# A change to a kernel

A Trainium2 kernel in raw Bass. Each change is traced through the code before it is run; then its result is given, and at the end why.

## The inputs

From the reference program:

~~~python
D_MODEL = 2048
BATCH = 1
SEQ = 256
DEPTH = 1
MLA_HEADS = 8
MLA_Q_RANK = 768
MLA_KV_RANK = 512
MLA_NOPE = 128
MLA_ROPE = 64
MLA_V = 128
ROPE_THETA = 10000.0
Q_BLOCK = 128
NSA_HEADS = 8
NSA_GROUPS = 2
NSA_HPG = NSA_HEADS // NSA_GROUPS
NSA_DK = 192
NSA_DV = 128
CMP_LEN = 32
CMP_STRIDE = 16
CMP_HIDDEN = 256
SLC_LEN = 64
SLC_TOPN = 16
WINDOW = 512
N_BRANCH = 3
NSA_Q_BLOCK = 64
REL_BUCKETS = 32
REL_MAX_DIST = 128
D_FF = 5632
EPS = 1e-6
MIX_WIDTH = MLA_HEADS * MLA_V + NSA_HEADS * NSA_DV
IN_SPLITS = (
    MLA_Q_RANK,
    MLA_KV_RANK,
    MLA_ROPE,
    NSA_HEADS * NSA_DK,
    N_BRANCH * NSA_GROUPS * NSA_DK,
    N_BRANCH * NSA_GROUPS * NSA_DV,
    NSA_HEADS * N_BRANCH,
)
D_IN = sum(IN_SPLITS)
kernel_name = 'hybrid_mla_nsa_macaron_adaln'
_drawn_inputs = setup_inputs
def setup_inputs(seed: int = 0) -> dict:
    key = jax.random.key(seed)
    keys = iter(jax.random.split(key, 40))
    L, D = DEPTH, D_MODEL
    def nrm(shape, s=1.0):
        return jax.random.normal(next(keys), shape, jnp.float32) * s
    def w(shape, fan_in, s=1.0):
        return nrm(shape, s * fan_in ** -0.5)
    def gain(shape):
        return 1.0 + nrm(shape, 0.02)
    return {
        'x': nrm((BATCH, SEQ, D)),
        'c': nrm((BATCH, D)),
        'w_ada': w((L, D, 9 * D), D, 0.5),
        'b_ada': nrm((L, 9 * D), 0.02),
        'norm_ffn1': gain((L, D)),
        'w1_gate': w((L, D, D_FF), D),
        'w1_up': w((L, D, D_FF), D),
        'w1_down': w((L, D_FF, D), D_FF),
        'norm_mix': gain((L, D)),
        'w_in': w((L, D, D_IN), D),
        'mla_q_norm': gain((L, MLA_Q_RANK)),
        'w_uq': w((L, MLA_Q_RANK, MLA_HEADS * (MLA_NOPE + MLA_ROPE)), MLA_Q_RANK),
        'mla_kv_norm': gain((L, MLA_KV_RANK)),
        'w_ukv': w((L, MLA_KV_RANK, MLA_HEADS * (MLA_NOPE + MLA_V)), MLA_KV_RANK),
        'pe_cmp_k': nrm((L, CMP_LEN, NSA_DK), 0.1),
        'w_cmp_k1': w((L, CMP_LEN * NSA_DK, CMP_HIDDEN), CMP_LEN * NSA_DK),
        'w_cmp_k2': w((L, CMP_HIDDEN, NSA_DK), CMP_HIDDEN),
        'pe_cmp_v': nrm((L, CMP_LEN, NSA_DV), 0.1),
        'w_cmp_v1': w((L, CMP_LEN * NSA_DV, CMP_HIDDEN), CMP_LEN * NSA_DV),
        'w_cmp_v2': w((L, CMP_HIDDEN, NSA_DV), CMP_HIDDEN),
        'rel_bias': nrm((REL_BUCKETS, NSA_HEADS), 0.1),
        'w_out': w((L, MIX_WIDTH, D), MIX_WIDTH),
        'norm_ffn2': gain((L, D)),
        'w2_gate': w((L, D, D_FF), D),
        'w2_up': w((L, D, D_FF), D),
        'w2_down': w((L, D_FF, D), D_FF),
        'norm_final': gain((D,)),
    }
def setup_inputs(seed=0):
    import zlib
    import numpy as np
    out = dict(_drawn_inputs(seed))
    spreads = {}
    factors = {'b_ada': 3.779,
     'norm_ffn1': 8.0,
     'norm_mix': 8.0,
     'mla_q_norm': 8.0,
     'mla_kv_norm': 8.0,
     'pe_cmp_k': 8.0,
     'w_cmp_k1': 3.644,
     'w_cmp_k2': 3.633,
     'pe_cmp_v': 40.092,
     'rel_bias': 24.502,
     'norm_ffn2': 23.001,
     'norm_final': 8.504}
    for name, (base, spread) in spreads.items():
        noise = np.random.default_rng([zlib.crc32(name.encode()), seed]).standard_normal(out[name].shape)
        drawn = base * np.exp(spread * noise) if base else spread * noise
        out[name] = __import__('jax').numpy.asarray(drawn.astype(out[name].dtype))
    for name, factor in factors.items():
        out[name] = (out[name] * factor).astype(out[name].dtype)
    return out
~~~

## The kernel

This version passes the check below. Parts that the changes do not touch are left out, as marked.

~~~python
from contextlib import ExitStack
import numpy as np
import concourse.bass as bass
from concourse import mybir
P = 128
F32 = mybir.dt.float32
F32R = mybir.dt.float32r
ALU = mybir.AluOpType
ACT = mybir.ActivationFunctionType
AX = mybir.AxisListType
D, SEQ, FF = 2048, 256, 5632
TT = SEQ // P
KD = D // P
KF = FF // P
CW = 512
Q_RANK, KV_RANK, ROPE, NOPE, VD = 768, 512, 64, 128, 128
HEADS = 8
DK = NOPE + ROPE
GROUPS, HPG = 2, 4
CMP_LEN, CMP_STRIDE, CMP_HID = 32, 16, 256
N_CMP = (SEQ - CMP_LEN) // CMP_STRIDE + 1
BUCKETS, MAX_DIST = 32, 128
EPS = 1e-6
# ... lines 24 to 26 left out
C_Q, C_KV, C_KR = 0, Q_RANK, Q_RANK + KV_RANK
C_NQ = C_KR + ROPE
C_NK = C_NQ + HEADS * DK
C_NV = C_NK + 3 * GROUPS * DK
C_NG = C_NV + 3 * GROUPS * VD
D_IN = C_NG + HEADS * 3
LAST_W = D_IN - (D_IN // CW) * CW
# ... lines 34 to 38 left out
STAGES = {"gu0": (FF // CW, KD), "dn0": (D // CW, KF // 2), "win": (D_IN // CW + 1, KD // 2),
          "uq": (HEADS * DK // CW, Q_RANK // P // 2), "ukv": (HEADS * 2 * P // CW, KV_RANK // P // 2),
          "wout": (D // CW, KD // 2), "gu1": (FF // CW, KD), "dn1": (D // CW, KF // 2)}
# ... lines 42 to 72 left out
    before, steps, uses, last, step = {}, {}, [0, 0], [None, None], 0
# ... lines 74 to 88 left out
class Unit:
    def __init__(self, stage, first, i=None, step=1, times=1):
        self.stage, self.first, self.i, self.step, self.times = stage, first, i, step, times
    def at(self, f):
        v = [f(self.first + r * self.step) for r in range(self.times)]
        if self.i is None or self.times == 1:
            return v[0]
        by = v[1] - v[0]
        assert all(b - a == by for a, b in zip(v, v[1:])), (self.stage, v)
        return self.i * by + v[0]
    def done(self, j):
        return self.at(lambda u: PANELS[self.stage, u, j][0] + 1)
    def slot(self, j):
        return PANELS[self.stage, self.first, j][3]
    def landed(self, j):
        return self.at(lambda u: 16 * PANELS[self.stage, u, j][1])
    def slot_free(self, j):
        if PANELS[self.stage, self.first, j][2] is None:
            return None
        return self.at(lambda u: PANELS[self.stage, u, j][2] + 1)
# ... lines 109 to 138 left out
def decoder_layer(nc, x, c, w_ada, b_ada, norm_ffn1, w1_gate, w1_up, w1_down, norm_mix, w_in,
# ... lines 140 to 154 left out
    out_t = out[0].rearrange("(t p) n -> p t n", p=P)
    with ExitStack() as ctx:
        def sb(name, shape, dt=F32, within=ctx):
            return within.enter_context(nc.sbuf_tensor(name, shape, dt))
        def sem(name):
            return ctx.enter_context(nc.semaphore(name))
        ident = sb("ident", [P, P])
        ones = sb("ones", [P, P])
        x_sb = sb("x_sb", [P, TT, D])
# ... lines 164 to 168 left out
        VROWS = {"ffn1": 0, "mix": 16, "ffn2": 32, "q": 48, "kv": 54, "c": 58}
# ... lines 170 to 173 left out
        stat = sb("stat", [P, 6, 4])
# ... lines 175 to 189 left out
        with ExitStack() as s:
            gate_b = sb("gate_b", [P, D], within=s)
            final_b = sb("final_b", [P, D], within=s)
# ... lines 193 to 215 left out
        with ExitStack() as s:
            proj = sb("proj", [P, TT, D_IN], within=s)
            q_mla = sb("q_mla", [P, TT, HEADS * DK], within=s)
            kT128 = sb("kT128", [P, 6, SEQ], within=s)
            kT64 = sb("kT64", [ROPE, 6, SEQ], within=s)
# ... lines 221 to 223 left out
            with ExitStack() as s2:
                kpe128 = sb("kpe128", [P, CMP_LEN, GROUPS * N_CMP], within=s2)
                kpe64 = sb("kpe64", [ROPE, CMP_LEN, GROUPS * N_CMP], within=s2)
                vpe = sb("vpe", [P, CMP_LEN, GROUPS * N_CMP], within=s2)
            kv_mla = sb("kv_mla", [P, TT, HEADS * 2 * P], within=s)
            with ExitStack() as s2:
# ... lines 230 to 232 left out
                peT = sb("peT", [P, 3, CMP_LEN], within=s2)
# ... lines 234 to 240 left out
        pe_sb = sb("pe_sb", [CMP_LEN, DK + VD])
        rstd_b = sb("rstd_b", [P, SEQ])
        x_sq = sb("x_sq", [P, TT, D // CW])
        cmp_p = norm_tmp
        o_nsa, o_mla = proj[:, :, 0:HEADS * VD], q_mla[:, :, 0:HEADS * VD]
        cmp_pT = kT128[:, 0:2, :]
        NSA = 2 * HEADS
        ps = ctx.enter_context(nc.psum_tensor("ps", [P, 8, CW], F32))
        T_BANK, ADA_BANK, MISC_BANK = 4, 6, 7
# ... lines 250 to 263 left out
        nrm = {n: {m: sem(f"{m}_{n}") for m in ("squares", "mean", "root", "xn_done", "turned", "tmp_done",
                                               "T_hi_done", "T_lo_done")}
               for n in ("ffn1", "mix", "ffn2", "mla", "o", "final")}
        gat = [{n: sem(f"{n}{f}") for n in ("diag_done", "gate_mm", "gate_b_done")} for f in range(3)]
        res = {n: {m: sem(f"{m}_{n}") for m in ("bank_read", "x_added")} for n in ("dn0", "wout", "dn1")}
        copied = {n: sem(f"copied_{n}") for n in ("win", "uq", "ukv")}
# ... lines 270 to 276 stand in the diff
                                 "cmp_turned", "cmp_copied", "cmp_pv", "cmp_o", "cmp_w_landed",
                                 "rope_landed")}
        final_done, final_b_landed, stored = sem("final_done"), sem("final_b_landed"), sem("stored")
        NORM_OF = {"gu0": "ffn1", "win": "mix", "gu1": "ffn2", "wout": "o"}
# ... lines 281 to 286 stand in the diff
        def shift_col(n, k):
            c = SHIFT_OF[n] * KD + k
            return mod_cols[:, c:c + 1]
        ada_by_pe = sem("ada_by_pe")
        def ada_use(q, p):
            return 2 * q + p // RING + 1 + (CMP_PANELS // RING if q >= LATE else 0)
        tile_done = sem("tile_done")
        TILE_BASE, n_units = {}, 0
        for stage in ("dn0", "win", "wout", "dn1"):
# ... lines 296 to 306 left out
        def _(sp):
            def load(U, j, src, width=CW):
                free = U.slot_free(j)
                if free is not None:
                    sp.wait_ge(lo_done, free)
                dst = raw[:, U.slot(j), :].rearrange("p (k n) -> p k n", k=2)[:, :, 0:width]
                sp.dma_start(dst, src).then_inc(raw_landed[U.slot(j)], 16)
            def columns(w, k, U, width=CW):
                return w[:, k:k + 2, bass.ds(U.at(lambda u: u * CW), width)]
            def load_ada(U, e, p):
                col = U.at(lambda u: ada_column(ADA_OF[U.stage, u][e][0]))
                q0, a = ADA_OF[U.stage, U.first][e]
                if p == 0:
                    if ADA_BEFORE[q0][1] is not None:
                        sp.wait_ge(acc_step, U.at(lambda u: ADA_BEFORE[ADA_OF[U.stage, u][e][0]][2]))
                    else:
                        sp.wait_ge(rows_set, 1)
                    sp.dma_start(b_row[0:1, a, :], b_ada[0:1, bass.ds(col * CW, CW)]).then_inc(b_landed[a], 16)
                if U.stage == "start":
                    r = U.first
                    if p % 2:
                        if U.first > 0 or p >= RING:
                            sp.wait_ge(ada_by_pe, r * 4 + (p - RING + 1) // 2)
                    elif U.first > 0 or p >= RING:
                        sp.wait_ge(acc_step, r * START_STEPS + (p - RING + 2 if p >= RING else p - RING + 1))
                elif q0 == LATE and p < RING:
                    sp.wait_ge(A["cw_used"], CMP_PANELS - RING + p + 1)
                elif U.stage == "gu0":
                    sp.wait_ge(acc_step, ada_steps(U, e, max(0, 2 * (p - RING + 1))))
                else:
                    sp.wait_ge(acc_step, ada_steps(U, e, 2 * (p - RING + 1)))
# ... lines 338 to 372 left out
            sp.wait_ge(copied["win"], 1)
            sp.dma_start(w2k[:, :, :], tiles(w_cmp_k2[0])).then_inc(A["cmp_w_landed"], 16)
            sp.dma_start(w2v[:, :, :], tiles(w_cmp_v2[0])).then_inc(A["cmp_w_landed"], 16)
# ... lines 376 to 381 left out
            for m in range(CMP_PANELS):
                l0 = m % 8 * 4
                if m < RING:
                    sp.wait_ge(acc_step, ADA_STEPS[LATE])
                else:
                    sp.wait_ge(A["cw_used"], m - RING + 1)
                rows, src = [(P, k1[0:P]), (ROPE, k1[P:DK]), (P, v1)][m // 8]
                sp.dma_start(ada_raw[0:rows, m % RING, :].rearrange("p (l n) -> p l n", l=4),
                             src[:, l0:l0 + 4, :]).then_inc(ada_landed[m % RING], 16)
                if m == RING:
                    sp.wait_ge(mm_done, Unit("win", STAGES["win"][0] - 1).done(KD // 2 - 1))
                    sp.dma_start(rope_sb[:, :, :, :], rope_c).then_inc(A["rope_landed"], 16)
                    sp.wait_ge(rev_stored, 16)
                    sp.dma_start(bias[:, :, :], bass.AP(tensor=bias_scratch, offset=P - 1,
                                                        ap=[[383, P], [P * 384, HEADS + 1], [1, SEQ]]))\
                        .then_inc(A["bias_landed"], 16)
            for i, (U, j, w) in enumerate(small[RING:]):
# ... lines 399 to 409 left out
            for U in units(sp, "wout", 1, STAGES["wout"][0]):
                load_unit(U, out_rows)
            load_unit(Unit("gu1", 0), gate_up(1))
            for a, b in ((1, 5), (5, STAGES["gu1"][0])):
                for U in units(sp, "gu1", a, b):
                    load_unit(U, gate_up(1))
            load_unit(Unit("dn1", 0), rows_of(down_w[1]))
            sp.wait_ge(gat[2]["gate_b_done"], 4)
            sp.dma_start(final_b[:, :], norm_final.rearrange("(a n) -> a n", a=1).broadcast_to([P, D]))\
# ... lines 419 to 430 stand in the diff
            pool.memset(ones[:, :], 1.0).then_inc(ones_set, 1)
            n_step = 0
            def rotate(t1, t2, cos, sin, tmp):
                nonlocal n_step
                for o, a, b in ((0, t1, cos), (1, t2, sin), (2, t1, sin), (3, t2, cos)):
                    pool.tensor_tensor(tmp[o], a, b, ALU.mult).then_inc(pool_step, 1)
# ... lines 437 to 442 left out
            def round_lo(n, r, T, k):
                pool.wait_ge(nrm[n]["T_hi_done"], r + 1)
                pool.tensor_tensor(T[1][:, k:k + 2, :].rearrange("p k n -> p (k n)"), norm_tmp[:, r % 2, :],
                                   T[0][:, k:k + 2, :].rearrange("p k n -> p (k n)").bitcast(F32), ALU.subtract)\
                    .then_inc(nrm[n]["T_lo_done"], 1)
            for r in range(KD // 2):
                round_lo("ffn1", r, (hT_hi, hT_lo), 2 * r)
            for r in range(5):
                round_lo("mla", r, cqT if r < 3 else ckvT, 2 * r if r < 3 else 2 * r - 6)
            half, hh = ROPE // 2, HEADS // 2
            pool.wait_ge(A["rope_landed"], 16)
            pool.wait_ge(mod_done, LATE)
            for t in range(TT):
                kr = proj[:, t, C_KR:C_KR + ROPE]
                rotate(kr[:, 0:half], kr[:, half:ROPE], rope_sb[:, t, 0, :], rope_sb[:, t, 1, :],
                       [rope_tmp[:, o, 0:half] for o in range(4)])
            pool.wait_ge(copied["uq"], 2 * STAGES["uq"][0])
# ... lines 460 to 466 left out
        def _(pe):
# ... lines 468 to 471 left out
            def panel(U, j, T, k, bank, first, last, width=CW, tile_ready=None):
# ... lines 473 to 475 left out
                for t in range(TT):
                    if tile_ready is not None:
                        tile_ready(t)
                    for kk in range(2):
                        mm = three(ps[:, bank + t, 0:width], T[0][:, k + kk, t * P:(t + 1) * P],
# ... lines 481 to 483 left out
                    if t == 0 and signal_tile:
                        mm.then_inc(tile_done, 1)
                mm.then_inc(mm_done, 1)
            def turn_ada(U, e):
                q = U.at(lambda u: ADA_OF[U.stage, u][e][0])
                a = ADA_OF[U.stage, U.first][e][1]
                pe.wait_ge(acc_step, ada_steps(U, e, START_STEPS if U.stage == "start" else KD))
                if not (U.stage == "start" and U.first == 0):
                    pe.wait_ge(mod_done, q)
                for b in range(4):
                    mm = pe.transpose(ps[:, ADA_BANK, b * P:(b + 1) * P], acc[:, a, b * P:(b + 1) * P], ident[:, :])
                mm.then_inc(acc_turned, 1)
            def start_ada(q, after):
                for p in (1, 3, 5, 7):
                    pe.wait_ge(ada_landed[p % RING], q * 32 + 16 * (p // RING + 1))
                    for kk in range(2):
                        k = 2 * p + kk
                        mm = pe.matmul(ps[0:1, ROW_BANK[q % 2], :], silu_c[:, k:k + 1],
# ... lines 502 to 505 left out
            def turn_norm(n, r, src):
# ... lines 507 to 513 left out
                for kk in range(2):
                    for t in range(TT):
                        dst = ps[:, T_BANK + r % nb, (kk * TT + t) * P:(kk * TT + t + 1) * P]
                        mm = pe.transpose(dst, src(2 * r + kk, t), ident[:, :])
# ... lines 518 to 520 left out
            def spread_rstd(n, bank):
                pe.wait_ge(nrm[n]["xn_done"], 1)
                for t in range(TT):
                    mm = pe.matmul(ps[:, bank, t * P:(t + 1) * P], ones[:, :], diag_r[:, t, :], start=True, stop=True)
# ... lines 525 to 580 left out
            pe.transpose(ps[:, MISC_BANK, 0:NV], v_rows[:, :], ident[0:NV, 0:NV]).then_inc(v_turned, 1)
# ... lines 582 to 584 left out
            def first_panel(j):
                if j % 2 == 0:
                    pe.wait_ge(nrm["ffn1"]["T_lo_done"], j // 2 + 1)
# ... lines 588 to 609 left out
            def first_rounds(n, src, added=None):
                for r in range(NBANKS[n]):
                    if added is not None:
                        pe.wait_ge(added, 2 * (r // 2) + 2)
                    turn_norm(n, r, src)
                    if r == 0 and n in RSTD_USE:
                        spread_rstd(n, MISC_BANK)
# ... lines 617 to 619 left out
            for U in units(pe, "dn0", 1, D // CW):
                down_unit(0, U)
            def project_in(U, width=CW):
                L = STAGES["win"][1]
                for j in range(L):
                    def tile_ready(t):
                        if j == 0 and U.first > 0:
                            pe.wait_ge(copied["win"], U.at(lambda u: 2 * (u - 1) + t + 1))
                        elif j == 0:
                            pe.wait_ge(res["dn0"]["bank_read"], 2 * (D // CW))
                    if U.first == 0:
                        rounds_ahead("mix", j)
                        pe.wait_ge(nrm["mix"]["T_lo_done"], j + 1)
                    panel(U, j, (hT_hi, hT_lo), 2 * j, 0, j == 0, j == L - 1, width, tile_ready)
                    if j == 0 and U.first > 0 and U.first % 2 == 0:
                        turn_ada(before(U), 0)
            pe.wait_ge(mod_done, ADA_OF["win", 1][0][0])
            first_rounds("mix", x_tile, res["dn0"]["x_added"])
# ... lines 638 to 661 stand in the diff
                                      proj[:, t, C_NV + g * VD:C_NV + (g + 1) * VD], ident[:, :])
            mm.then_inc(A["v_turned_c"], 1)
            pe.wait_ge(mod_done, LATE)
            for m in range(CMP_PANELS):
                which, l0 = m // 8, m % 8 * 4
                if m % 8 == 0:
                    pe.wait_ge(A["kpe_done"], (4, 8, 12)[which])
                pe.wait_ge(ada_landed[m % RING], 16 * (2 * LATE + m // RING + 1))
                blocks, rows = ((kpe128, P), (kpe64, ROPE), (vpe, P))[which]
                for l in range(4):
                    mm = pe.matmul(ps[0:GROUPS * N_CMP, 6 + which // 2, 0:CMP_HID], blocks[:, l0 + l, :],
                                   ada_raw[0:rows, m % RING, l * CMP_HID:(l + 1) * CMP_HID],
                                   start=m in (0, 16) and l == 0, stop=m in (15, 23) and l == 3)
                mm.then_inc(A["cw_used"], 1)
# ... lines 676 to 682 stand in the diff
            n = GROUPS * N_CMP
            def turn_hidden():
                pe.wait_ge(nrm["mla"]["tmp_done"], 5)
                pe.wait_ge(A["hid_done"], 2)
                for i in range(4):
                    mm = pe.transpose(ps[:, 4, i * 32:i * 32 + n], hid[:, i // 2, i % 2 * P:(i % 2 + 1) * P],
                                      ident[0:n, 0:n])
                mm.then_inc(A["hid_turned"], 1)
            def compressed_keys():
                pe.wait_ge(A["hidT_copied"], 1)
                pe.wait_ge(A["cmp_w_landed"], 32)
                for rows, c0 in ((P, 0), (ROPE, P)):
                    for i in range(2):
                        mm = pe.matmul(ps[0:rows, 5, c0 // 4:c0 // 4 + n], w2k[:, i, c0:c0 + rows], hidT[:, i, :],
                                       start=i == 0, stop=i == 1)
                mm.then_inc(A["kc_mm"], 1)
            def compressed_values():
                for g in range(GROUPS):
                    for h in range(HPG):
                        for i in range(2):
                            mm = pe.matmul(ps[32 * h:32 * h + N_CMP, 6 + g, h * VD:(h + 1) * VD],
                                           hidT[:, 2 + i, g * N_CMP:(g + 1) * N_CMP], w2v[:, i, :],
                                           start=i == 0, stop=i == 1)
                mm.then_inc(A["kc_mm"], 1)
            between_units = {("uq", 0): turn_hidden, ("uq", 1): compressed_keys, ("uq", 2): compressed_values}
            for stage, T, n0 in (("uq", cqT, 0), ("ukv", ckvT, 3)):
                for u in range(STAGES[stage][0]):
                    L = STAGES[stage][1]
                    b = 2 * ((u + (stage == "ukv")) % 2)
                    def tile_ready(t):
                        if u >= 2:
                            pe.wait_ge(copied[stage], 2 * (u - 2) + t + 1)
                        elif stage == "ukv":
                            pe.wait_ge(copied["uq"], 2 * (u + 1) + t + 1)
                        elif u == 1:
                            pe.wait_ge(A["kpe_done"], 12)
                    for j in range(L):
                        if u == 0:
                            pe.wait_ge(nrm["mla"]["T_lo_done"], n0 + j + 1)
                        panel(Unit(stage, u), j, T, 2 * j, b, j == 0, j == L - 1,
                              tile_ready=tile_ready if j == 0 else None)
                    if (stage, u) in between_units:
                        between_units[stage, u]()
            turn_ada(Unit("late", 0), 0)
            pe.wait_ge(pool_step, 6 * TT)
            pe.wait_ge(A["hidT_copied"], 1)
            for t in range(TT):
                mm = pe.transpose(ps[0:ROPE, T_BANK, t * P:(t + 1) * P], proj[:, t, C_KR:C_KR + ROPE], ident[:, :])
            mm.then_inc(A["kr_turned"], 1)
            pe.wait_ge(A["kc_copied"], 2)
            pe.wait_ge(A["vc_copied"], 2 * HPG)
            def turn_q(u):
# ... lines 735 to 743 left out
                if e == HEADS:
                    pe.wait_ge(A["cmp_read"], TT)
# ... lines 746 to 748 left out
                for t in range(TT):
                    cols = slice(t * P, (t + 1) * P)
                    cols2 = slice(SEQ + t * P, SEQ + (t + 1) * P)
                    if nsa:
                        q0 = C_NQ + h * DK
                        pe.transpose(ps[:, T_BANK, cols], proj[:, t, q0:q0 + NOPE], ident[:, :])
                        mm = pe.transpose(ps[0:ROPE, T_BANK, cols2], proj[:, t, q0 + NOPE:q0 + DK], ident[:, :])
                    else:
                        pe.transpose(ps[:, T_BANK, cols], q_mla[:, t, h * DK:h * DK + NOPE], ident[:, :])
                        pe.transpose(ps[:, T_BANK, cols2], kv_mla[:, t, h * 2 * P:h * 2 * P + P], ident[:, :])
                        mm = pe.transpose(ps[0:ROPE, T_BANK + 1, cols], q_mla[:, t, h * DK + NOPE:(h + 1) * DK],
                                          ident[:, :])
                mm.then_inc(A["q_turned"], 1)
            def score(u):
# ... lines 763 to 771 left out
                else:
                    pe.wait_ge(copied["ukv"], 2 * STAGES["ukv"][0])
                kx = (1 + u % 2) * GROUPS + h // HPG
                for t in range(TT):
                    w = (t + 1) * P
                    dst = ps[:, 2 + u % 2, t * P:t * P + w]
                    pe.matmul(dst, qkT[:, b, t * P:(t + 1) * P],
                              kT128[:, kx, 0:w] if nsa else qkT[:, b, SEQ:SEQ + w], start=True, stop=False)
                    mm = pe.matmul(dst, qrT[:, b, t * P:(t + 1) * P],
                                   kT64[:, kx, 0:w] if nsa else krT[:, 0:w], start=False, stop=True)
                mm.then_inc(A["scored"], 1)
                if nsa and u % 2 == 0:
                    g = h // HPG
                    for t in range(TT):
                        dst = ps[:, 5, t * SEQ + h * 32:t * SEQ + h * 32 + N_CMP]
                        pe.matmul(dst, qkT[:, b, t * P:(t + 1) * P], kc128[:, g * N_CMP:(g + 1) * N_CMP],
                                  start=True, stop=False)
                        mm = pe.matmul(dst, qrT[:, b, t * P:(t + 1) * P], kc64[:, g * N_CMP:(g + 1) * N_CMP],
                                       start=False, stop=True)
                    mm.then_inc(A["cmp_scored"], 1)
            def turn_p(u):
# ... lines 793 to 797 left out
                for b in range(3):
                    mm = pe.transpose(ps[:, 6 + u % 2, b * P:(b + 1) * P], probs[:, u % 2, b * P:(b + 1) * P],
                                      ident[:, :])
                mm.then_inc(A["p_turned"], 1)
            def times_v(u):
# ... lines 803 to 805 left out
                for t in range(TT):
                    for kt in range(t + 1):
# ... lines 808 to 812 left out
                        mm = pe.matmul(ps[:, u % 2, t * P:(t + 1) * P], probsT[:, u % 2, (t + kt) * P:(t + kt + 1) * P],
                                       v, start=kt == 0, stop=kt == t)
                mm.then_inc(A["pv_done"], 1)
            def turn_cmp():
                pe.wait_ge(A["qk_copied"], 2 * HEADS)
                pe.wait_ge(A["qr_copied"], HEADS)
                for t in range(TT):
                    pe.wait_ge(A["cmp_exped"], t + 1)
                    for g in range(GROUPS):
                        mm = pe.transpose(ps[:, T_BANK + t, g * P:(g + 1) * P], cmp_p[:, t, g * P:(g + 1) * P],
# ... lines 823 to 882 left out
        def _(act):
# ... lines 884 to 913 left out
            def round_hi(n, r, T, k):
# ... lines 915 to 920 left out
                if n == "ffn1":
                    for kk in range(2):
                        at = src[:, kk * SEQ:(kk + 1) * SEQ]
                        ins = act.activation(at, at, ACT.Identity, bias=shift_col(n, k + kk))
                    ins.then_inc(shifted, 1)
                    act.wait_ge(shifted, r + 1)
                if n in ("mix", "ffn2"):
                    for kk in range(2):
                        ins = act.activation(T[:, k + kk, :], src[:, kk * SEQ:(kk + 1) * SEQ], ACT.Identity,
                                             bias=shift_col(n, k + kk))
                else:
                    ins = act.activation(T[:, k:k + 2, :].rearrange("p k n -> p (k n)"), src, ACT.Copy)
# ... lines 933 to 999 left out
            copy_rstd("ffn1", T_BANK)
            for j in range(0, KD, 4):
# ... lines 1002 to 1005 left out
                if j == KD - 4:
# ... lines 1007 to 1015 left out
            for U in units(act, "dn0", 1, D // CW):
                down_unit(0, U)
            def project_in(U):
                for j in range(STAGES["win"][1]):
                    hi(U, j)
                    if j == 1:
                        copy_out("win", before(U), proj, 0)
            fresh_unit("mix", Unit("win", 0), 1, res["dn0"]["x_added"], Unit("dn0", D // CW - 1))
            for U in units(act, "win", 1, STAGES["win"][0] - 1, 2):
# ... lines 1025 to 1043 stand in the diff
            for i in range(2):
                act.wait_ge(A["cw_used"], (16, 24)[i])
                act.activation(hid[:, i, :], ps[0:GROUPS * N_CMP, 6 + i, 0:CMP_HID], ACT.Silu)\
                   .then_inc(A["hid_done"], 1)
            small_units = [("uq", u) for u in range(STAGES["uq"][0])] + [("ukv", u) for u in range(STAGES["ukv"][0])]
            def copy_small(i):
                stage, u = small_units[i]
                copy_out(stage, Unit(stage, u), q_mla if stage == "uq" else kv_mla, 2 * (i % 2))
            for i, (stage, u) in enumerate(small_units):
# ... lines 1053 to 1058 left out
            act.activation(krT[:, :], ps[0:ROPE, T_BANK, 0:SEQ], ACT.Copy).then_inc(A["kr_copied"], 1)
            def copy_q(u):
# ... lines 1061 to 1067 left out
                if nsa:
                    act.activation(qkT[:, e % 2, 0:SEQ], ps[:, T_BANK, 0:SEQ], ACT.Copy)
                    act.activation(qrT[:, e % 2, :], ps[0:ROPE, T_BANK, SEQ:2 * SEQ], ACT.Copy)\
                       .then_inc(A["qk_copied"], 1)
                else:
                    act.activation(qkT[:, e % 2, :], ps[:, T_BANK, :], ACT.Copy).then_inc(A["qk_copied"], 1)
            def exps(u):
                act.wait_ge(A["neg_done"], u + 1)
                for t in range(TT):
                    sl = slice(t * P, t * P + (t + 1) * P)
                    act.activation(probs[:, u % 2, sl], probs[:, u % 2, sl], ACT.Exp, bias=neg_max[:, u, t:t + 1],
                                   scale=SCALE, accum_out=row_sum[:, u, t:t + 1]).then_inc(A["exped"], 1)
            def copy_p(u):
# ... lines 1081 to 1083 left out
                act.activation(probsT[:, u % 2, :], ps[:, 6 + u % 2, 0:3 * P], ACT.Copy).then_inc(A["pT_copied"], 1)
            last = NSA + HEADS
            for s in range(last + 3):
# ... lines 1087 to 1095 left out
                if s == last:
                    for t in range(TT):
                        act.wait_ge(A["cmp_turned"], t + 1)
                        act.activation(cmp_pT[:, t, :], ps[:, T_BANK + t, 0:SEQ], ACT.Copy).then_inc(A["cmp_copied"], 1)
# ... lines 1100 to 1125 left out
        def _(dve):
            steps = 0
            def then_wait(ins):
                nonlocal steps
                steps += 1
                ins.then_inc(dve_step, 1)
                dve.wait_ge(dve_step, steps)
# ... lines 1133 to 1250 left out
            def gate_diag(f, c, seg):
                if c >= 2:
                    dve.wait_ge(gat[f]["gate_mm"], c - 1)
                for b in range(4):
                    col = seg * KD + 4 * c + b
                    ins = dve.tensor_scalar(norm_tmp[:, c % 2, b * P:(b + 1) * P], ident[:, :],
# ... lines 1257 to 1266 left out
            def first_features(i):
                cols = slice(4 * i, 4 * i + 4)
# ... lines 1269 to 1347 left out
            for U in units(dve, "dn0", 1, D // CW):
                down_unit(0, U)
            fresh_unit(Unit("win", 0), "mix", 4, 20, 1,
                       lambda: residual(Unit("dn0", D // CW - 1), gate_b))
            for U in units(dve, "win", 1, STAGES["win"][0] - 1, 2):
                for j in range(8):
                    lo(U, j)
                    ada_between(U, j)
                    if j == 3 and U.first % 2 == 0:
                        sum_ada(before(U), 0)
# ... lines 1358 to 1376 stand in the diff
                        blocks = src(g)[:, 16 * a:16 * a + 16 * N_CMP].rearrange("p (n b) -> p b n", b=16)
# ... lines 1378 to 1383 stand in the diff
                for t in range(TT):
                    at = proj[:, t, c0:c0 + w]
                    dve.tensor_scalar(at, at, stat[:, 5, 2 * i + t:2 * i + t + 1], None, ALU.mult)\
                       .then_inc(nrm["mla"]["xn_done"], 1)
            for j in range(STAGES["uq"][1]):
                lo(Unit("uq", 0), j)
            then_wait(dve.memset(v_cmp[:, :, :], 0.0))
            dve.wait_ge(A["gates_exp"], 1)
            then_wait(dve.tensor_scalar(gates[:, :, :], gates[:, :, :], 1.0, None, ALU.add))
            then_wait(dve.reciprocal(gates[:, :, :], gates[:, :, :]))
            for r in range(5):
                round_tmp("mla", r)
            n = GROUPS * N_CMP
# ... lines 1397 to 1400 left out
            def copy_keys():
                dve.wait_ge(A["kc_mm"], 1)
                dve.tensor_copy(kc128[:, :], ps[:, 5, 0:n]).then_inc(A["kc_copied"], 1)
                dve.tensor_copy(kc64[:, :], ps[0:ROPE, 5, 32:32 + n]).then_inc(A["kc_copied"], 1)
            def copy_values():
                dve.wait_ge(A["kc_mm"], 2)
                for g in range(GROUPS):
                    for h in range(HPG):
                        rows, cols = slice(32 * h, 32 * h + N_CMP), slice(h * VD, (h + 1) * VD)
                        dve.tensor_copy(v_cmp[rows, g, cols], ps[rows, 6 + g, cols]).then_inc(A["vc_copied"], 1)
# ... lines 1411 to 1420 left out
            def copy_qr(u):
                if u >= NSA:
# ... lines 1423 to 1425 left out
                    dve.tensor_copy(qrT[:, e % 2, :], ps[0:ROPE, T_BANK + 1, 0:SEQ]).then_inc(A["qr_copied"], 1)
            def maxima(u):
# ... lines 1428 to 1433 left out
                for t in range(TT):
                    sl = slice(t * P, t * P + (t + 1) * P)
# ... lines 1436 to 1439 left out
                dve.tensor_scalar(neg_max[:, u, :], row_max[:, u, :], -SCALE, None, ALU.mult).then_inc(A["neg_done"], 1)
            def outputs(u):
# ... lines 1442 to 1449 left out
                for t in range(TT):
                    dst, src = o[:, t, h * VD:(h + 1) * VD], ps[:, u % 2, t * P:(t + 1) * P]
                    if nsa and u % 2:
                        dve.wait_ge(A["o_done"], 2 * u)
                        ins = dve.scalar_tensor_tensor(dst, src, coef[:, u, t:t + 1], dst, ALU.mult, ALU.add)
                    else:
                        ins = dve.tensor_scalar(dst, src, coef[:, u, t:t + 1], None, ALU.mult)
# ... lines 1457 to 1475 left out
            def cmp_coef(t):
# ... lines 1477 to 1479 left out
                then_wait(dve.tensor_scalar(s, s, 1e-30, None, ALU.max))
                then_wait(dve.reciprocal(s, s))
                then_wait(dve.tensor_tensor(s, s, gates[:, t, :].rearrange("p (h b) -> p h b", b=3)[:, :, 0], ALU.mult))
            def cmp_outputs(t):
                for h in range(HEADS):
                    if h % HPG == 0:
                        dve.wait_ge(A["cmp_pv"], 2 * t + h // HPG + 1)
                    dst = o_nsa[:, t, h * VD:(h + 1) * VD]
# ... lines 1488 to 1525 left out
            for U in units(dve, "wout", 1, D // CW):
# ... lines 1527 to 1530 left out
            fresh_unit(Unit("gu1", 0), "ffn2", 7, LATE + 2, 2,
                       lambda: residual(Unit("wout", D // CW - 1), gate2))
            for a, b in ((1, 5), (5, FF // CW)):
                for U in units(dve, "gu1", a, b):
                    gate_up_unit(1, U)
            down_unit(1, Unit("dn1", 0))
            for U in units(dve, "dn1", 1, D // CW):
                down_unit(1, U)
# ... lines 1539 to 1549 stand in the diff
        "norm_final"]
_OUTS = [((1, SEQ, D), "float32")]
def kernel(**inputs):
    import numpy as _np
    import concourse.bacc as _bacc
    from concourse import mybir as _mybir
# ... lines 1556 to 1562 left out
    for i, (shape, dtype) in enumerate(_OUTS):
# ... lines 1564 to 1569 left out
~~~

## The check

Each version is built for the chip and then run in the instruction-level simulator with its race detector on. The run must end, and the outputs must be finite and agree with the reference within bounds. A version can fail by a data race, a semaphore race, a deadlock, NaN or inf, wrong values, a read of memory that it has not written, or a refusal by the build. The simulator fills memory that was never written with NaN and refuses most reads of bytes that still belong to an earlier tile.

## Change 1, to the kernel above

~~~diff
--- before.py
+++ after.py
@@ -270,7 +270,7 @@
         A = {n: sem(n) for n in ("bias_landed", "kr_turned", "kr_copied",
                                  "q_turned", "qk_copied", "qr_copied", "scored", "maxed", "neg_done", "exped",
                                  "p_turned", "pT_copied", "pv_done", "o_done",
-                                 "k_turned", "kT_copied", "v_turned_c", "pe_turned", "cmp_read",
+                                 "k_turned", "kT_copied", "kT64_copied", "v_turned_c", "pe_turned", "cmp_read",
                                  "kpe_done", "cw_used", "hid_done", "hid_turned", "hidT_copied",
                                  "kc_mm", "kc_copied", "vc_copied", "gates_exp",
                                  "gates_done", "cmp_scored", "cmp_ready", "cmp_exped",
@@ -281,6 +281,8 @@
         ada_after = {"gu0": 4, "dn0": 4, "win": 0, "gu1": 4}
         NBANKS = {"ffn1": 1, "mix": 3, "ffn2": 2, "mla": 2, "o": 3}
         ROW_BANK = (MISC_BANK, T_BANK + 1)
+        FINAL_PIECES = [(t, c) for t in range(TT) for c in range(D // CW)]
+        KEY_BANK = (T_BANK, 2, T_BANK)
         SHIFT_OF = {"ffn1": 0, "mix": 3, "ffn2": 6}
         RSTD_USE = {"ffn1": 1, "mix": 2, "ffn2": 3}
         rstd_mm, rstd_b_done, shifted = sem("rstd_mm"), sem("rstd_b_done"), sem("shifted")
@@ -419,12 +421,11 @@
                 .then_inc(final_b_landed, 16)
             for U in units(sp, "dn1", 1, STAGES["dn1"][0]):
                 load_unit(U, rows_of(down_w[1]))
-            for t in range(TT):
-                for h in range(2):
-                    sp.wait_ge(final_done, 2 * t + h + 1)
-                    sl = slice(h * D // 2, (h + 1) * D // 2)
-                    sp.dma_start(out_t[:, t, sl], x_sb[:, t, sl]).then_inc(stored, 16)
-            sp.wait_ge(stored, 16 * 2 * TT)
+            for i, (t, c) in enumerate(FINAL_PIECES):
+                sp.wait_ge(final_done, i + 1)
+                sl = slice(c * CW, (c + 1) * CW)
+                sp.dma_start(out_t[:, t, sl], x_sb[:, t, sl]).then_inc(stored, 16)
+            sp.wait_ge(stored, 16 * TT * (D // CW))
         @block.gpsimd
         def _(pool):
             pool.memset(b_row[:, :, :], 0.0).then_inc(rows_set, 1)
@@ -638,24 +639,27 @@
             project_in(Unit("win", 0))
             for U in units(pe, "win", 1, STAGES["win"][0] - 1, 2):
                 project_in(U)
-            project_in(Unit("win", STAGES["win"][0] - 1), LAST_W)
-            pe.wait_ge(copied["win"], 2 * (C_NV // CW + 1))
-            pe.wait_ge(nrm["mix"]["tmp_done"], KD // 2)
-            for r in range(3):
-                if r > 0:
-                    pe.wait_ge(A["kT_copied"], 2 * r)
+            def turn_keys(r):
                 for i in range(2):
                     for t in range(TT):
                         k0 = C_NK + (2 * r + i) * DK
                         cols = slice(i * SEQ + t * P, i * SEQ + (t + 1) * P)
-                        pe.transpose(ps[:, T_BANK, cols], proj[:, t, k0:k0 + P], ident[:, :])
-                        mm = pe.transpose(ps[0:ROPE, T_BANK + 1, cols], proj[:, t, k0 + P:k0 + DK], ident[:, :])
+                        pe.transpose(ps[:, KEY_BANK[r], cols], proj[:, t, k0:k0 + P], ident[:, :])
+                        mm = pe.transpose(ps[0:ROPE, KEY_BANK[r] + 1, cols], proj[:, t, k0 + P:k0 + DK], ident[:, :])
                 mm.then_inc(A["k_turned"], 1)
             id32 = ident[0:CMP_LEN, 0:CMP_LEN]
-            pe.transpose(ps[:, 3, 0:32], pe_sb[:, 0:P], id32)
-            pe.transpose(ps[0:ROPE, 3, 32:64], pe_sb[:, P:DK], id32)
-            pe.transpose(ps[:, 3, 64:96], pe_sb[:, DK:DK + VD], id32).then_inc(A["pe_turned"], 1)
-            pe.wait_ge(copied["win"], 2 * STAGES["win"][0])
+            pe.transpose(ps[:, MISC_BANK, 0:32], pe_sb[:, 0:P], id32)
+            pe.transpose(ps[0:ROPE, MISC_BANK, 32:64], pe_sb[:, P:DK], id32)
+            pe.transpose(ps[:, MISC_BANK, 64:96], pe_sb[:, DK:DK + VD], id32).then_inc(A["pe_turned"], 1)
+            pe.wait_ge(copied["win"], 2 * ((C_NV - 1) // CW + 1))
+            pe.wait_ge(nrm["mix"]["tmp_done"], KD // 2)
+            turn_keys(0)
+            turn_keys(1)
+            project_in(Unit("win", STAGES["win"][0] - 1), LAST_W)
+            pe.wait_ge(A["kT_copied"], 2)
+            pe.wait_ge(A["kT64_copied"], 2)
+            turn_keys(2)
+            pe.wait_ge(copied["win"], 2 * ((C_NV + GROUPS * VD - 1) // CW + 1))
             for g in range(GROUPS):
                 for t in range(TT):
                     mm = pe.transpose(ps[:, 2, g * SEQ + t * P:g * SEQ + (t + 1) * P],
@@ -676,7 +680,8 @@
                 if m % 3 == 2 and m >= 8 and m < 23:
                     r = (m - 8) // 3
                     if r == 0:
-                        pe.wait_ge(A["kT_copied"], 6)
+                        pe.wait_ge(A["kT_copied"], 3)
+                        pe.wait_ge(A["kT64_copied"], 3)
                         pe.wait_ge(nrm["mla"]["xn_done"], 4)
                     c0 = C_Q if r < 3 else C_KV - 6 * P
                     turn_norm("mla", r, lambda k, t: proj[:, t, c0 + k * P:c0 + (k + 1) * P])
@@ -1025,19 +1030,22 @@
                 project_in(U)
             last_in = Unit("win", STAGES["win"][0] - 1)
             project_in(last_in)
+            def copy_keys(r):
+                act.wait_ge(A["k_turned"], r + 1)
+                act.activation(kT128[:, 2 * r:2 * r + 2, :].rearrange("p k n -> p (k n)"), ps[:, KEY_BANK[r], :],
+                               ACT.Copy).then_inc(A["kT_copied"], 1)
+            copy_keys(0)
+            copy_keys(1)
+            for i, (c0, w) in enumerate(((C_Q, Q_RANK), (C_KV, KV_RANK))):
+                for t in range(TT):
+                    act.activation(q_mla[:, t, c0:c0 + w], proj[:, t, c0:c0 + w], ACT.Square,
+                                   accum_out=stat[:, 0, 2 * i + t:2 * i + t + 1]).then_inc(nrm["mla"]["squares"], 1)
             for j in range(STAGES["uq"][1]):
                 hi(Unit("uq", 0), j)
             copy_out("win", last_in, proj, 0, LAST_W)
-            for r in range(3):
-                act.wait_ge(A["k_turned"], r + 1)
-                act.activation(kT128[:, 2 * r:2 * r + 2, :].rearrange("p k n -> p (k n)"), ps[:, T_BANK, :],
-                               ACT.Copy).then_inc(A["kT_copied"], 1)
+            copy_keys(2)
             act.activation(gates[:, :, :], proj[:, :, C_NG:D_IN], ACT.Exp, scale=-1.0).then_inc(A["gates_exp"], 1)
             load_root_table()
-            for i, (c0, w) in enumerate(((C_Q, Q_RANK), (C_KV, KV_RANK))):
-                for t in range(TT):
-                    act.activation(q_mla[:, t, c0:c0 + w], proj[:, t, c0:c0 + w], ACT.Square,
-                                   accum_out=stat[:, 0, 2 * i + t:2 * i + t + 1]).then_inc(nrm["mla"]["squares"], 1)
             root("mla", 4)
             for r in range(5):
                 round_hi("mla", r, cqT[0] if r < 3 else ckvT[0], 2 * r if r < 3 else 2 * r - 6)
@@ -1358,19 +1366,11 @@
             U = Unit("win", STAGES["win"][0] - 1)
             for j in range(8):
                 lo(U, j)
-            for r in range(3):
+            def copy_rope_keys(r):
                 dve.wait_ge(A["k_turned"], r + 1)
-                dve.tensor_copy(kT64[:, 2 * r:2 * r + 2, :].rearrange("p k n -> p (k n)"), ps[0:ROPE, T_BANK + 1, :])\
-                   .then_inc(A["kT_copied"], 1)
-            dve.wait_ge(A["pe_turned"], 1)
-            for i, rows in enumerate((P, ROPE, P)):
-                ins = dve.tensor_copy(peT[0:rows, i, :], ps[0:rows, 3, 32 * i:32 * i + 32])
-            then_wait(ins)
-            dve.wait_ge(A["kT_copied"], 6)
-            for i, (rows, dst, src) in enumerate(((P, kpe128, lambda g: kT128[:, g, :]), (ROPE, kpe64, lambda g: kT64[:, g, :]),
-                                                  (P, vpe, lambda g: ps[:, 2, g * SEQ:(g + 1) * SEQ]))):
-                if i == 2:
-                    dve.wait_ge(A["v_turned_c"], 1)
+                dve.tensor_copy(kT64[:, 2 * r:2 * r + 2, :].rearrange("p k n -> p (k n)"), ps[0:ROPE, KEY_BANK[r] + 1, :])\
+                   .then_inc(A["kT64_copied"], 1)
+            def add_position(i, rows, dst, src):
                 for g in range(GROUPS):
                     for a in range(2):
                         ls = slice(16 * a, 16 * a + 16)
@@ -1378,6 +1378,19 @@
                         dve.tensor_tensor(dst[:, ls, g * N_CMP:(g + 1) * N_CMP], blocks,
                                           peT[0:rows, i, ls].unsqueeze(2).broadcast_to([rows, 16, N_CMP]), ALU.add)\
                            .then_inc(A["kpe_done"], 1)
+            copy_rope_keys(0)
+            copy_rope_keys(1)
+            dve.wait_ge(A["pe_turned"], 1)
+            for i, rows in enumerate((P, ROPE, P)):
+                ins = dve.tensor_copy(peT[0:rows, i, :], ps[0:rows, MISC_BANK, 32 * i:32 * i + 32])
+            then_wait(ins)
+            dve.wait_ge(A["kT_copied"], 1)
+            add_position(0, P, kpe128, lambda g: kT128[:, g, :])
+            dve.wait_ge(A["kT64_copied"], 1)
+            add_position(1, ROPE, kpe64, lambda g: kT64[:, g, :])
+            copy_rope_keys(2)
+            dve.wait_ge(A["v_turned_c"], 1)
+            add_position(2, P, vpe, lambda g: ps[:, 2, g * SEQ:(g + 1) * SEQ])
             dve.wait_ge(nrm["mla"]["squares"], 4)
             rstd("mla", [(0, TT, Q_RANK), (TT, 2 * TT, KV_RANK)])
             for i, (c0, w) in enumerate(((C_Q, Q_RANK), (C_KV, KV_RANK))):
@@ -1539,11 +1552,10 @@
             residual(Unit("dn1", D // CW - 1), gate_b)
             x_rstd("final")
             dve.wait_ge(final_b_landed, 16)
-            for t in range(TT):
-                for h in range(2):
-                    sl = slice(h * D // 2, (h + 1) * D // 2)
-                    dve.scalar_tensor_tensor(x_sb[:, t, sl], x_sb[:, t, sl], stat[:, 5, t:t + 1], final_b[:, sl],
-                                             ALU.mult, ALU.mult).then_inc(final_done, 1)
+            for t, c in FINAL_PIECES:
+                sl = slice(c * CW, (c + 1) * CW)
+                dve.scalar_tensor_tensor(x_sb[:, t, sl], x_sb[:, t, sl], stat[:, 5, t:t + 1], final_b[:, sl],
+                                         ALU.mult, ALU.mult).then_inc(final_done, 1)
 _INS = ["x", "c", "w_ada", "b_ada", "norm_ffn1", "w1_gate", "w1_up", "w1_down", "norm_mix", "w_in",
         "mla_q_norm", "w_uq", "mla_kv_norm", "w_ukv", "pe_cmp_k", "w_cmp_k1", "w_cmp_k2", "pe_cmp_v",
         "w_cmp_v1", "w_cmp_v2", "rel_bias", "w_out", "norm_ffn2", "w2_gate", "w2_up", "w2_down",
~~~

### Trace

1. Hunks in the diff's order.
 - Names: semaphore `kT64_copied` is added. `FINAL_PIECES` is 2 × 4 = 8 pairs. `KEY_BANK = (4, 2, 4)`.
 - SP: eight stores of 512 columns replace four of 1024, on `final_done` and `stored`.
 - PE: position transposes move from bank 3 to bank 7 and ahead of the waits. Key rounds 0 and 1 move before the last `win` unit, into banks 4/5 and 2/3. Round 2 and the values follow it. The wait for all of `copied["win"]` becomes a smaller one.
 - PE, compression loop: `kT_copied` 6 becomes `kT_copied` 3 plus `kT64_copied` 3.
 - ACT: key copies 0 and 1 and the four squares move before `hi(uq)`; copy 2 stays after the last `copy_out`.
 - - DVE: the rope-key copies are split, and position sums start after the copies of rounds 0 and 1, before round 2.
 - DVE end: eight final pieces.

2. Column counts. C_NK = 64 + 1280 + 1536 = 2880, C_NV = 4032, C_NG = 4800, D_IN = 4824. `win` has units 0 to 9, and unit 9 is 216 wide from column 4608. Keys read 2880 to 4031; column 4031 is in unit 7. The wait `2 * ((C_NV - 1) // CW + 1)` is 2 × 8 = 16, which is units 0 to 7 copied. Values read 4032 to 4287; 4287 // 512 = 8, so that wait is 18, which includes unit 8. Neither reads unit 9. Both counts cover their reads.

3. Can the early key rounds hang PE? PE has issued unit 8 before waiting for 16. ACT copies unit 7 at `j == 1` of unit 8's `project_in`, which does not need unit 9 on PE. `tmp_done` 8 belongs to the mix norm, used since unit 0. Rounds 0 and 1 wait for no key copy. Unit 9 then needs `copied["win"]` 17 and 18, given by ACT at `j == 1` of its own unit 9. After unit 9 PE waits `kT_copied` 2: ACT reaches `copy_keys(1)` after `hi` of unit 9, with `k_turned` already able to reach 2. DVE reaches `copy_rope_keys(1)` after `lo` of unit 9. Round 2 raises `k_turned` to 3 for both. ACT's last `copy_out` needs only unit 9's tiles. No cycle.

4. Banks of the key rounds. Unit 9 uses banks 0 and 1 (`panel(..., 0, ...)`).
 - Round 0, banks 4/5: the mix norm's transposes were read by then, closed by `tmp_done` 8 as to the temporary copies.
 - - Round 1, banks 2/3: the previous users are the up-projection tiles of `gu0`, which DVE reads before its `bank_read` increments, and unit 0 waited `bank_read` for all 8.
 - Round 2, banks 4/5: PE waits `kT_copied` 2 and `kT64_copied` 2, so ACT has read bank 4 and DVE bank 5.
 - Values, bank 2: the same `kT_copied` 2 says ACT finished round 1's read of bank 2.
 In each round ACT reads one bank and DVE the next, so those two never meet in one bank.

5. Bank 7 for `pe_sb`. The earlier content is the mix `spread_rstd`. Its reader is ACT's rstd copy, whose result feeds the mix temporaries; PE waited for `T_lo_done` through 8 in unit 0, downstream of that. `turn_ada` uses bank 6. The next writer of bank 7 is `6 + which // 2` with which = 2, at m = 16, after `kpe_done` 12. DVE copies `peT` from bank 7 before any `kpe_done` increment. That orders read before write. The landing wait for `pe_sb` is in left-out lines; moving the transposes earlier leans on it, and the printed text cannot settle it.

6. The removed `copied["win"]` 20 protected something: banks 0 and 1 before `uq` unit 0. Its `tile_ready` waits for nothing at u = 0. What now orders ACT's read of unit 9 before PE writes bank 0? PE first waits `nrm["mla"]["T_lo_done"]` 1. Pool gives it after `T_hi_done`, which ACT gives in `round_hi("mla")`, placed after `copy_out("win", last_in, ...)` in its queue. The Trainium skill states that ScalarE's queue is strict FIFO; the code also relies on one increment covering a preceding ACT copy, as in `copy_q`. DVE's `gates_exp` wait is a second link, because `gates_exp` also follows that copy. The bank is protected.

7. Other users of the old wait. Unit 9's columns in `proj` are values of the last branch and gates. The values are read in `times_v`, long after `copied["uq"]` waits, which follow on ACT. The gate exponent reads ACT's own copy of unit 9. Previously three key activations lay between; now one, itself behind `k_turned` 3. Neither order has a printed wait on `copied["win"]` there, and `copy_out`'s body is left out. The skill's stale-read measurement for ScalarE concerns an accumulator used as the next `scale`, and one intervening operation is reported as removing such hazards on DVE. This is weaker than an explicit wait, a residual risk.

8. Squares moved. They read `proj` columns 0 to 1279, units 0 to 2, covered since `k_turned` 1 follows PE's wait for 16. Outputs go to `q_mla` columns 0 to 1279, not yet used by `uq` copies. `stat[:, 0, 0:4]` had its mix reader on DVE before `tmp_done` 8, which also lies behind `k_turned`. DVE scales `proj` only after `squares` 4. The pool rotates columns 1280 to 1343, disjoint. Is Square available before `load_root_table`? The skill lists square among the low-error functions and says the back end puts a load before an activation that needs one.

9. DVE sums. `add_position(0)` waits `kT_copied` 1: round 0 filled kT128 indices 0 and 1, which are g = 0, 1. `add_position(1)` waits `kT64_copied` 1, DVE's own copy, likewise indices 0 and 1. Four increments each give 4, 8, 12, matching `(4, 8, 12)[which]`. `peT` is behind `then_wait`. Slices end at 16 + 240 = 256, in range. The third sum reads bank 2 after `v_turned_c`, and `uq` unit 1 writes bank 2 only after `kpe_done` 12.

10. Compression loop. m = 0 needs `kpe_done` 4, m = 8 needs 8. At m = 8, r = 0: `kT_copied` 3 and `kT64_copied` 3 come from `copy_keys(2)` and `copy_rope_keys(2)`, whose `k_turned` 3 PE gave earlier. `xn_done` 4 needs `v_turned_c`, also before the loop, and ACT's root, which needs only earlier items. Totals on each semaphore are exactly 3, so no printed wait asks for 6. A left-out wait for 6 would hang; none is visible.

11. Names: ACT's `copy_keys(r)` and DVE's later `copy_keys()` live in separate functions. `mm` after the value loop is assigned in it. `KEY_BANK` precedes the blocks.

12. Final pieces. i = 0 is (0, 0), i = 3 is (0, 3), i = 7 is (1, 3); both engines use the same list. SP waits i + 1 on in-order DVE increments; the pieces tile 2048 columns. The end wait is 16 × 2 × 4 = 128, the sum of eight stores. Each piece is written once, and its store waits for it.

13. Weighing: no fault is established. The riskiest new access is PE's write of banks 0/1 in `uq` unit 0 without the old wait, closed by `pe.wait_ge(nrm["mla"]["T_lo_done"], n0 + j + 1)` through ACT's queue. Remaining doubts are the unseen `pe_sb` landing wait and the shorter gap before the gate exponent; either would show as a race. The forecast is a pass.

Verdict before the run: it passes the check (chance of passing: 85 in 100).

### Result

The version failed with a data race.

~~~text
RaceCondition: Single-core race (core 0)
READ(proj) without proper synchronization with prior op WRITE(proj) which is Activation instruction #496, but this READ is only synchronized with Activation instructions through #488.
Prior Instruction I-7344 : ACT Activation wait:S[tile_done]>=14 out=[dt.float32@proj_set+4608:[[9648, 128], [1, 216]]] in=[dt.float32@ps_set:[[4096, 128], [1, 216]], 0, 1, 0] func=ActivationFunctionType.Copy  update:S[copied_win]++1
Current Instruction I-7349 : ACT Activation out=[dt.float32@gates_set:[[48, 128], [1, 48]]] in=[dt.float32@proj_set+4800:[[9648, 128], [4824, 2], [1, 24]], 0, -1, 0] func=ActivationFunctionType.Exp  update:S[gates_exp]++1
~~~

## Trying a fix

Step 7 found this race: I-7349's `gates` read starts at `proj` column 4800, inside I-7344's write from 4608. It needs Activation #496, but synchronization reaches only #488. A wait for all 20 `copied["win"]` increments, directly before the read, supplies the missing order.

~~~diff
--- before.py
+++ after.py
@@ -1045,4 +1045,5 @@
             copy_out("win", last_in, proj, 0, LAST_W)
             copy_keys(2)
+            act.wait_ge(copied["win"], 2 * STAGES["win"][0])
             act.activation(gates[:, :, :], proj[:, :, C_NG:D_IN], ACT.Exp, scale=-1.0).then_inc(A["gates_exp"], 1)
             load_root_table()
~~~

Ten units with two tile copies each give exactly 20 increments, all issued on ACT before the new wait, so it adds no cycle and no later increment can disturb it. It also orders the reads of banks 0 and 1 before the norm rounds that release `uq`. The moved squares already lie behind `k_turned` and PE's wait for 16. A second fault may still hide in left-out lines, but the printed waits cover the other moved accesses. Chance of passing: 86 in 100.

The patched version passed the check.

The pass confirms that the added wait closes the reported race; the patched version was not run on a chip. The patch cures the fault: it orders both tile copies before the gate Exp and keeps every move of the change. The forecast's "the printed waits cover the other moved accesses" goes too far: step 5 found the `pe_sb` landing wait in left-out lines. The try's count of 20 increments, all on ACT, rests in part on the left-out body of `copy_out`; the message shows one such copy, and the removed PE wait asked for the same 20.

## Why change 1 failed

Issue order on ACT does not prove completion to the checker; the Trainium skill's "VectorE: DVE Perf Modes" says that AWS's compiler treats a same-engine read-after-write as needing a semaphore. Before the change, round 2 on PE waited for `kT_copied` 4, given by two key copies on ACT, queued after the last `copy_out`, and two on DVE, so `k_turned` 3 proved it complete. Harm on a chip is unclear: at least one activation lies between, and the skill's stale cases are consecutive instructions.

The trace in hindsight. Step 7 reached the exact place, noting that neither order "has a printed wait on `copied["win"]` there", then left it as "a residual risk". It described the old protection as "three key activations lay between" and never followed the `kT_copied` wait. The old `pe.wait_ge(A["kT_copied"], 2 * r)` gives 4 at r = 2, through copies of which ACT's are placed after `copy_out`; the new `pe.wait_ge(A["kT_copied"], 2)` counts copies placed before it. That comparison, all in printed lines, shows the lost link.

Step 7 also carried DVE's one-intervening-operation measurement over to ScalarE as reassurance, though it is no ordering rule for the checker.

Step 6's conclusion holds for PE, since `T_lo_done` follows a later ACT completion; that order does not reach ACT's own read. Step 13 ranked that PE write as riskiest, above the gate Exp, and forecast a pass with step 7's missing order still unresolved.

To carry over. When a change moves instructions or waits around a write and a read on one engine, find the semaphore chain that proved the write complete before the read. Check that its signal still comes from the write itself or from a later compute instruction or drain on that engine, and that a wait before the read still depends on it; instructions in between are not such a chain.
